# A change to a kernel

A Trainium2 kernel in Tile for eight cores. Each change is traced through the code before it is run; then its result is given, and at the end why.

## The inputs

From the reference program:

~~~python
D_MODEL = 1024
BATCH = 1
SEQ = 512
DEPTH = 1
HGRN_HEADS = 8
HGRN_DK = 128
HGRN_DV = 128
HGRN_WIDTH = HGRN_HEADS * HGRN_DK
HGRN_CHUNK = 64
CONV_CH = D_MODEL // 2
CONV_WIDTH = 31
N_EXPERTS = 16
N_GROUPS = 4
EXPERTS_PER_GROUP = N_EXPERTS // N_GROUPS
TOP_K = 2
EXPERT_FF = 512
IN_COLS = 4 * HGRN_WIDTH + 2 * CONV_CH + 2 * D_MODEL
EPS = 1e-6
kernel_name = "hgrn2_conformer_gated_moe_adaln"
_drawn_inputs = setup_float32
def setup_float32(seed: int = 0) -> dict:
    key = jax.random.key(0)
    ks = jax.random.split(key, 24)
    f32 = jnp.float32
    def nrm(k, shape, scale):
        return jax.random.normal(k, shape, f32) * scale
    H_DV = HGRN_HEADS * HGRN_DV
    return {
        "x": nrm(ks[0], (BATCH, SEQ, D_MODEL), 1.0),
        "c": nrm(ks[1], (BATCH, D_MODEL), 1.0),
        "w_ada": nrm(ks[2], (DEPTH, D_MODEL, 6 * D_MODEL), 0.5 * D_MODEL ** -0.5),
        "b_ada": nrm(ks[3], (DEPTH, 6 * D_MODEL), 0.02),
        "norm_mix_g": 1.0 + nrm(ks[4], (DEPTH, D_MODEL), 0.02),
        "w_in": nrm(ks[5], (DEPTH, D_MODEL, IN_COLS), D_MODEL ** -0.5),
        "hgrn_lb_logits": nrm(ks[6], (DEPTH, HGRN_WIDTH), 0.5),
        "hgrn_onorm_g": 1.0 + nrm(ks[7], (DEPTH, HGRN_HEADS, HGRN_DV), 0.02),
        "w_o_hgrn": nrm(ks[8], (DEPTH, H_DV, D_MODEL), H_DV ** -0.5),
        "conv_w": nrm(ks[9], (DEPTH, CONV_WIDTH, CONV_CH), CONV_WIDTH ** -0.5),
        "conv_b": nrm(ks[10], (DEPTH, CONV_CH), 0.02),
        "conv_ln_g": 1.0 + nrm(ks[11], (DEPTH, CONV_CH), 0.02),
        "conv_ln_b": nrm(ks[12], (DEPTH, CONV_CH), 0.02),
        "w_o_conv": nrm(ks[13], (DEPTH, CONV_CH, D_MODEL), CONV_CH ** -0.5),
        "w_out": nrm(ks[14], (DEPTH, D_MODEL, D_MODEL), D_MODEL ** -0.5),
        "norm_ffn_g": 1.0 + nrm(ks[15], (DEPTH, D_MODEL), 0.02),
        "w_router": nrm(ks[16], (D_MODEL, N_EXPERTS), D_MODEL ** -0.5),
        "router_bias": nrm(ks[17], (N_EXPERTS,), 0.01),
        "w_gate_e": nrm(ks[18], (DEPTH, N_EXPERTS, D_MODEL, EXPERT_FF), D_MODEL ** -0.5),
        "w_up_e": nrm(ks[19], (DEPTH, N_EXPERTS, D_MODEL, EXPERT_FF), D_MODEL ** -0.5),
        "w_down_e": nrm(ks[20], (DEPTH, N_EXPERTS, EXPERT_FF, D_MODEL), EXPERT_FF ** -0.5),
        "final_norm_g": 1.0 + nrm(ks[21], (D_MODEL,), 0.02),
    }
def setup_float32(seed=0):
    import zlib
    import numpy as np
    out = dict(_drawn_inputs(seed))
    spreads = {}
    factors = {'norm_mix_g': 4.899,
     'hgrn_onorm_g': 22.958,
     'conv_b': 34.136,
     'conv_ln_g': 51.424,
     'conv_ln_b': 64.0,
     'final_norm_g': 7.608,
     'norm_ffn_g': 8.0,
     'router_bias': 8.0}
    for name, (base, spread) in spreads.items():
        noise = np.random.default_rng([zlib.crc32(name.encode()), seed]).standard_normal(out[name].shape)
        drawn = base * np.exp(spread * noise) if base else spread * noise
        out[name] = __import__('jax').numpy.asarray(drawn.astype(out[name].dtype))
    for name, factor in factors.items():
        out[name] = (out[name] * factor).astype(out[name].dtype)
    return out
def setup_inputs():
    return {k: jnp.asarray(v).astype(jnp.bfloat16) for k, v in setup_float32(0).items()}
~~~

## The kernel

This version passes the check below. Parts that the changes do not touch are left out, as marked.

~~~python
import numpy as np
from concourse import mybir
import concourse.bass as bass
BF = mybir.dt.bfloat16
F16 = mybir.dt.float16
F32 = mybir.dt.float32
FR = mybir.dt.float32r
AF = mybir.ActivationFunctionType
OP = mybir.AluOpType
AX = mybir.AxisListType
GROUPS = [list(range(8))]
EPS = 1e-6
def input_shard_spec():
    a8 = ("core_a", "core_b", "hbm")
    return {
        "w_gate_e": (None, a8, None, None),
        "w_up_e": (None, a8, None, None),
        "w_down_e": (None, a8, None, None),
    }
def _consts():
    u = np.arange(128)[:, None]
    t = np.arange(128)[None, :]
    mats = [(u == t)]
    for h in (2, 4, 8, 16, 32, 64):
        r = (t // (2 * h)) * 2 * h + h - 1
        mats.append(((t > r) & (u > r) & (u <= t)) | ((t <= r) & (u > t) & (u <= r)))
    mats.append(u <= t)
    mats.append(u > t)
    mats.append(np.ones((128, 128), bool))
    masks = [(u == t)]
    for h in (1, 2, 4, 8, 16, 32, 64):
        m = (u // (2 * h) == t // (2 * h)) & (u % (2 * h) < h) & (t % (2 * h) >= h)
        masks.append(m[:, (np.arange(128) % (2 * h)) >= h])
    id2 = (u % 64) == np.arange(64)[None, :]
    mats = np.concatenate(mats, 1)
    masks = np.concatenate(masks, 1)
    return mats.astype(np.float16), masks.astype(np.float16), id2.astype(np.float16)
def kernel(tc, ins, outs):
    ET = mybir.EngineType
    sb_cm = tc.sbuf_pool(name="sb", bufs=1)
    wk2_cm = tc.sbuf_pool(name="wk2", bufs=2)
    ps_cm = tc.psum_pool(name="ps", bufs=1)
    with sb_cm as sb, wk2_cm as wk2, ps_cm as ps:
        with tc.manual_schedule(engines={ET.PE, ET.Activation, ET.DVE, ET.SP, ET.Pool}):
            _body(tc, ins, outs, sb, wk2, ps)
def _body(tc, ins, outs, sb, wk2, ps):
    nc = tc.nc
    V, A, G, PE, SP = nc.vector, nc.scalar, nc.gpsimd, nc.tensor, nc.sync
    out = outs[0]
    mats_np, masks_np, id2_np = _consts()
    mats_d = nc.inline_tensor(mats_np, name="c_mats")
    masks_d = nc.inline_tensor(masks_np, name="c_masks")
    id2_d = nc.inline_tensor(id2_np, name="c_id2")
    NB = {"F": 3, "D": 2, "S": 2, "O": 1}
    def bank(tag, dtype=F32, shape=(128, 512)):
        return ps.tile(list(shape), dtype, name="bank" + tag, tag="bank" + tag, bufs=NB[tag])
    bulk = []
    def ld(o, i, paced=True, depth=2):
        ins_ = SP.dma_start(out=o, in_=i)
        if paced:
            if len(bulk) >= depth:
                tc.add_manual_dep(ins_.ins, bulk[-depth].ins.name,
                                  mybir.DependencyInfo(mybir.DependencyClass.Sync, mybir.DependencyReason.DATA),
                                  reason="pace")
            bulk.append(ins_)
        return ins_
    win, w_ada, x = ins["w_in"], ins["w_ada"], ins["x"]
    xt = sb.tile([128, 4, 1024], BF, name="xt")
    for j in range(2):
        A.dma_start(out=xt[:, j], in_=x[0, j * 128 : (j + 1) * 128, :])
    crow = sb.tile([16, 128], BF, name="crow")
    SP.dma_start(out=crow[0:8, :], in_=ins["c"][0].rearrange("(k f) -> k f", f=128))
    SP.dma_start(out=crow[8:16, :], in_=ins["norm_mix_g"][0].rearrange("(k f) -> k f", f=128))
    pid = SP.partition_id()
    bada1 = sb.tile([1, 256], BF, name="bada1")
    SP.dma_start(out=bada1[:], in_=ins["b_ada"][0:1, bass.ds(pid * 256, 256)])
    wada1 = sb.tile([128, 8, 256], BF, name="wada1")
    SP.dma_start(out=wada1[:], in_=w_ada[0, :, bass.ds(pid * 256, 256)].rearrange("(k p) c -> p k c", p=128))
    W = sb.tile([128, 8, 7, 128], BF, name="W")
    def ldw(slot, col, n=128, off=0, **kw):
        ld(W[:, :, slot, off : off + n],
           win[0, :, bass.ds(pid * n + col, n)].rearrange("(k p) c -> p k c", p=128), **kw)
    for j in range(2, 4):
        SP.dma_start(out=xt[:, j], in_=x[0, j * 128 : (j + 1) * 128, :])
    rows = sb.tile([32, 128], BF, name="rows")
    rowon = sb.tile([1, 128], BF, name="rowon")
    rows2 = sb.tile([33, 128], BF, name="rows2")
    G.memset(rows2[:], 0.0)
    rows3 = sb.tile([16, 64], BF, name="rows3")
    mats = sb.tile([128, 10, 128], F16, name="mats")
    masks = sb.tile([128, 576], F16, name="masks")
    id2 = sb.tile([128, 64], F16, name="id2")
# ... lines 93 to 110 left out
    bada2 = sb.tile([1, 512], BF, name="bada2")
# ... lines 112 to 114 left out
    wada2 = sb.tile([128, 8, 512], BF, name="wada2")
# ... lines 116 to 118 left out
    onesb = sb.tile([128, 128], BF, name="onesb")
    V.memset(onesb[:], 1.0)
    eps_t = sb.tile([128, 2], F32, name="eps_t")
    V.memset(eps_t[:, 0:1], EPS)
    V.memset(eps_t[:, 1:2], 512 * EPS)
    ones = sb.tile([128, 128], F16, name="ones")
    V.memset(ones[:], 1.0)
    identb_t = sb.tile([128, 128], BF, name="identb")
    G.affine_select(identb_t[:], onesb[:], pattern=[[-1, 128]], compare_op=OP.is_equal, fill=0.0, base=0, channel_multiplier=1)
    identb = identb_t[:]
    ident_t = sb.tile([128, 128], F16, name="ident")
    G.affine_select(ident_t[:], ones[:], pattern=[[-1, 128]], compare_op=OP.is_equal, fill=0.0, base=0, channel_multiplier=1)
    ident = ident_t[:]
    U = sb.tile([128, 272], F16, name="U")
    G.memset(U[:], 0.0)
    onem = sb.tile([64, 64], FR, name="onem")
# ... lines 135 to 137 left out
    ce = sb.tile([128, 8], F32, name="ce")
# ... lines 139 to 141 left out
    cact = sb.tile([128, 8], F16, name="cact")
    V.tensor_tensor(cact[:], pr[:, 0:8], ce[:], OP.mult)
    gmix = sb.tile([128, 8], F32, name="gmix")
    V.tensor_copy(gmix[:], pr[:, 8:16])
    def matvec(wt, btile, n):
        p = bank("F", F32, (128, n))
        for j in range(n):
            for k in range(8):
                PE.matmul(p[:, j : j + 1], lhsT=wt[:, k, j * 128 : (j + 1) * 128], rhs=cact[:, k : k + 1],
                          start=(k == 0), stop=False)
            PE.matmul(p[:, j : j + 1], lhsT=btile[0:1, j * 128 : (j + 1) * 128], rhs=ones[0:1, 0:1],
                      start=False, stop=True)
        return p
    m1s = sb.tile([128, 2], F32, name="m1s")
    m1 = sb.tile([128, 8, 2], F32, name="m1")
    m2 = sb.tile([128, 8, 4], F32, name="m2")
    uo = sb.tile([64, 8, 2, 32], FR, name="uo")
    oo = sb.tile([128, 8, 64], F16, name="oo")
    gates = sb.tile([128, 2, 8, 64], F32, name="gates")
# ... lines 161 to 163 left out
    def xchg(dst, src, **how):
        r = c1.sems[c1n[0]]
        c1n[0] += 1
        inc = c1.remote_dma_broadcast_einops(dst, src, remote_sem=r, **how)
        c1.wait_inc(r, inc, acquire=[dst])
    ss = sb.tile([128, 4], F32, name="ss")
    lr = sb.tile([128, 4], F32, name="lr")
    rx = sb.tile([128, 4], F32, name="rx")
    rxh = sb.tile([128, 4], BF, name="rxh")
    rxl = sb.tile([128, 4], F32, name="rxl")
    dg = sb.tile([128, 4, 2, 128], BF, name="dg")
    hT = sb.tile([128, 8, 512], FR, name="hT")
    def stat(j):
        junk = wk2.tile([128, 1024], BF, name="junk", tag="junk")
        if j % 2 == 0:
            A.activation(junk[:], xt[:, j], AF.Square, accum_out=ss[:, j : j + 1])
        else:
            V.scalar_tensor_tensor(junk[:], xt[:, j], 1.0, xt[:, j], OP.mult, OP.mult, accum_out=ss[:, j : j + 1])
    def rstd(jp):
        c2 = slice(2 * jp, 2 * jp + 2)
        A.activation(lr[:, c2], ss[:, c2], AF.Ln, scale=1.0 / 1024, bias=eps_t[:, 0:1])
        A.activation(rx[:, c2], lr[:, c2], AF.Exp, scale=-0.5)
        V.tensor_copy(rxh[:, c2], rx[:, c2])
        V.tensor_tensor(rxl[:, c2], rx[:, c2], rxh[:, c2], OP.subtract)
        for j in (2 * jp, 2 * jp + 1):
            V.tensor_scalar_mul(dg[:, j, 0, :], identb, rx[:, j : j + 1])
            V.tensor_scalar_mul(dg[:, j, 1, :], identb, rxl[:, j : j + 1])
    def xT(jp, tags):
        banks = [bank(t, F32, (128, 2, 2, 128)) for t in tags]
        for k in range(8):
            for jj in range(2):
                j = 2 * jp + jj
                for s_ in range(2):
                    PE.matmul(banks[k // 2][:, k % 2, jj, :], lhsT=xt[:, j, k * 128 : (k + 1) * 128], rhs=dg[:, j, s_, :],
                              start=(k % 2 == 0 and jj == 0 and s_ == 0), stop=(s_ == 1), skip_group_check=True)
        return banks
# ... lines 200 to 205 left out
    W32 = sb.tile([128, 8, 7, 128], FR, name="W32")
# ... lines 207 to 215 left out
    A1 = sb.tile([128, 8], F32, name="A1")
# ... lines 217 to 226 left out
    def tok_proj(js):
        for k in range(8):
            for j in js:
                PE.matmul(pfi[j // 2][:, (j % 2) * 256 : (j % 2) * 256 + 256], lhsT=hT[:, k, j * 128 : (j + 1) * 128],
                          rhs=W32[:, k, 0:2, :], start=(k == 0 and j % 2 == 0), stop=(k == 7), skip_group_check=True)
# ... lines 232 to 234 left out
    for half, tg_ in enumerate(("xt", "W")):
        w_ = sb.tile([64, 4, 1024], BF, name=f"woc{half}", tag=tg_)
        woc.append(w_)
    who = sb.tile([128, 8, 1024], BF, name="who")
    wout = sb.tile([128, 8, 1024], BF, name="wout")
    xo = sb.tile([64, 1024], BF, name="xo")
# ... lines 241 to 245 left out
    wrb = sb.tile([128, 8, 16], BF, name="wrb")
    ld(wrb[:], ins["w_router"].rearrange("(k p) e -> p k e", p=128), paced=False)
    rb = sb.tile([64, 16], BF, name="rb")
    ld(rb[:], ins["router_bias"][:].partition_broadcast(64), paced=False)
    for h in range(4):
        ld(wout[:, 2 * h : 2 * h + 2], ins["w_out"][0, h * 256 : h * 256 + 256, :].rearrange("(r p) c -> p r c", p=128))
    esel_np = np.zeros((8, 16, 2, 128), np.float16)
    for r in range(8):
        for j in range(2):
            esel_np[r, 2 * r + j, j, :] = 1
    esel_d = nc.inline_tensor(esel_np.reshape(8, 16, 256), name="c_esel")
    tri_np = np.tile(np.tril(np.ones((4, 4)), -1).reshape(1, 16), (64, 1)).astype(np.float32)
    tri_d = nc.inline_tensor(tri_np, name="c_tri")
    esel = sb.tile([16, 2, 128], F16, name="esel")
    tri = sb.tile([64, 16], F32, name="tri")
    ld(esel[:], esel_d[bass.ds(pid, 1), :, :].rearrange("o e (j p) -> (o e) j p", j=2), paced=False)
    ld(tri[:], tri_d[:, :], paced=False)
    sp = sb.tile([128, 4, 128], F16, name="sp")
    vv = sb.tile([128, 4, 128], F16, name="vv")
    def fi(jj, w):
        return pfi[jj][:].rearrange("p (j w c) -> p j w c", j=2, w=2)[:, :, w, :]
    def logf_part(jj):
        cl = wk2.tile([128, 2, 128], F32, name="t1", tag="t1")
        V.tensor_scalar(cl[:], fi(jj, 0), -85.0, None, OP.max)
        A.activation(cl[:], cl[:], AF.Exp, scale=-1.0)
        A.activation(sp[:, jj * 2 : jj * 2 + 2, :], cl[:], AF.Ln, bias=1.0)
    def vv_part(jj):
        t2 = wk2.tile([128, 2, 128], F32, name="t2", tag="t2")
        A.activation(t2[:], fi(jj, 1), AF.Tanh, scale=0.5)
        V.scalar_tensor_tensor(vv[:, jj * 2 : jj * 2 + 2, :], t2[:], 1.0, fi(jj, 1), OP.add, OP.mult)
    def proj_mm(p, slot, ks):
        for k in ks:
            PE.matmul(p[:], lhsT=W32[:, k, slot, :], rhs=hT[:, k, :], start=(k == 0), stop=(k == 7))
    qT = sb.tile([128, 512], FR, name="qT")
    kT = sb.tile([128, 512], FR, name="kT")
    po = bank("O")
    def decay(terms):
        p = bank("D")
        for j in range(4):
            for n, (src, m) in enumerate(terms[j]):
                PE.matmul(p[:, j * 128 : (j + 1) * 128], lhsT=sp[:, src, :],
                          rhs=(ident if m == 0 else mats[:, m, :]),
                          start=(n == 0), stop=(n == len(terms[j]) - 1))
        return p
# ... lines 290 to 295 left out
    total = 4 + 4 + 6 * 4 + 2 + 2
    def omm(s, tcols, P_):
        PE.matmul(tcols, lhsT=vv[:, s, :], rhs=P_, start=(nmm[0] == 0), stop=(nmm[0] == total - 1),
                  skip_group_check=True)
        nmm[0] += 1
    dps, Xs, Ps, Es, sps = {}, {}, {}, {}, {}
    def D(l):
        dps[l] = decay(terms[l])
    def E(l):
        Es[l] = wk2.tile([128, 512], F32, name="E", tag="E", bufs=3)
        A.activation(Es[l][:], dps[l][:], AF.Exp, scale=-1.0)
    def halves(t, h):
        v = t[:].rearrange("p (b two h) -> p b two h", two=2, h=h)
        return v[:, :, 0, :], v[:, :, 1, :]
    def X(l, first=None):
        Xt = wk2.tile([128, 512], F16, name="X", tag="X", bufs=3)
        Xs[l] = Xt
        h = 1 << l
        x0_, x1_ = halves(Xt, h)
        e0_, e1_ = halves(Es[l], h)
        (first or G).tensor_tensor(x0_, halves(kT, h)[0], e0_, OP.mult)
        V.tensor_tensor(x1_, halves(qT, h)[1], e1_, OP.mult)
    def second(ap, l, j):
        h = 1 << l
        return ap[:, j * 128 : (j + 1) * 128].rearrange("p (b two h) -> p b two h", two=2, h=h)[:, :, 1, :]
    def S(l):
        p = bank("S")
        sps[l] = p
        for j in range(4):
            c = slice(j * 128, (j + 1) * 128)
            if l == "d":
                PE.matmul(p[:, c], lhsT=kT[:, c], rhs=qT[:, c], start=True, stop=True)
            elif l <= 6:
                PE.matmul(p[:, j * 64 : j * 64 + 64], lhsT=(kT if l == 0 else Xs[l])[:, c], rhs=second(Xs[l], l, j),
                          start=True, stop=True)
        if l == 7:
            for b in range(2):
                PE.matmul(p[:, b * 128 : (b + 1) * 128], lhsT=Xs[l][:, b * 256 : b * 256 + 128],
                          rhs=Xs[l][:, b * 256 + 128 : b * 256 + 256], start=True, stop=True)
        if l == 8:
            for s_ in range(2):
                PE.matmul(p[:, s_ * 256 : (s_ + 1) * 256], lhsT=Xs[l][:, s_ * 128 : (s_ + 1) * 128],
                          rhs=Xs[l][:, 256:512], start=True, stop=True)
    def P(l):
        p = sps[l]
        if l == "d":
            t = wk2.tile([128, 4, 128], F16, name="Pd", tag="Pd", bufs=1)
            V.tensor_tensor(t[:], p[:].rearrange("p (j t) -> p j t", j=4),
                            masks[:, 0:128].unsqueeze(1).to_broadcast([128, 4, 128]), OP.mult)
        elif l <= 6:
            t = wk2.tile([128, 4, 64], F16, name="P", tag="P")
            V.tensor_tensor(t[:], p[:, 0:256].rearrange("p (j t) -> p j t", j=4),
                            masks[:, 128 + l * 64 : 192 + l * 64].unsqueeze(1).to_broadcast([128, 4, 64]), OP.mult)
        elif l == 7:
            t = wk2.tile([128, 2, 128], F16, name="P7", tag="P")
            V.tensor_copy(t[:], p[:, 0:256].rearrange("p (j t) -> p j t", j=2))
        else:
            t = wk2.tile([128, 2, 256], F16, name="P8", tag="Pd", bufs=1)
            V.tensor_copy(t[:], p[:].rearrange("p (j t) -> p j t", j=2))
        Ps[l] = t
    def O(l):
        t = Ps[l]
        if l == "d":
            for j in range(4):
                omm(j, po[:, j * 128 : (j + 1) * 128], t[:, j, :])
        elif l <= 6:
            for j in range(4):
                omm(j, second(po, l, j), t[:, j, :])
        elif l == 7:
            for b in range(2):
                omm(2 * b, po[:, b * 256 + 128 : b * 256 + 256], t[:, b, :])
        else:
            for s_ in range(2):
                omm(s_, po[:, 256:512], t[:, s_, :])
# ... lines 370 to 375 left out
    wT = sb.tile([128, 34], F32, name="wT")
    V.tensor_copy(wT[:], pr2[:])
    cdiag = sb.tile([128, 16, 2, 64], F16, name="cdiag")
    G.memset(cdiag[0:64, 0:1, 1, :], 0.0)
    cd = [(0, 0, 0, 16, 0), (1, 1, 0, 16, 0), (1, 0, 0, 16, 1), (0, 1, 1, 16, 1)]
    def cdiag_part(i, eng):
        q, p_, d0, d1, w0 = cd[i]
        q_ = slice(q * 64, q * 64 + 64)
        n = d1 - d0
        eng.tensor_tensor(cdiag[q_, d0:d1, p_, :], id2[q_].unsqueeze(1).to_broadcast([64, n, 64]),
                          wT[q_, w0 : w0 + 2 * n : 2].unsqueeze(2).to_broadcast([64, n, 64]), OP.mult)
# ... lines 387 to 398 left out
    X0 = sb.tile([128, 512], FR, name="X0")
    Xs[0] = X0
    V.tensor_tensor(halves(X0, 1)[1], halves(qT, 1)[1], halves(Es[0], 1)[1], OP.mult)
    cdiag_part(0, G)
    cdiag_part(1, G)
# ... lines 404 to 409 left out
    tb = sb.tile([64, 512], F32, name="tb")
    A.activation(tb[:], pcab[64:128, :], AF.Tanh, scale=0.5)
    E(2)
    P("d")
# ... lines 414 to 440 left out
    sog = sb.tile([128, 512], F32, name="sog")
    A.activation(sog[:], pog[:], AF.Tanh, scale=0.5)
    S(3)
    pc = bank("F", F32, (128, 256))
    def conv_mm(rng):
        for i in rng:
            PE.matmul(pc[:], lhsT=cdiag[:, i].rearrange("p a b -> p (a b)"), rhs=U[:, i : i + 256],
                      start=(i == 0), stop=(i == 15))
# ... lines 449 to 462 left out
    us = sb.tile([128, 256], FR, name="us")
    V.tensor_scalar(us[:], pc[:], 0.5, wT[:, 32:33], OP.mult, OP.add)
    for p_ in range(2):
        xchg(uo[:, :, p_, :], us[p_ * 64 : p_ * 64 + 64, :].rearrange("p (s t) -> p s t", s=8),
             rearrange="R p S t -> S p R t")
    S(5)
# ... lines 469 to 490 left out
    cols = sb.tile([128, 34], F32, name="cols")
# ... lines 492 to 496 left out
    sq = sb.tile([128, 512], BF, name="sq")
    rn = sb.tile([128, 512], F32, name="rn", tag="X0")
    og = sb.tile([128, 512], F16, name="og")
    pss = bank("S")
    TH = [slice(0, 256), slice(256, 512)]
    def o_sq(h):
        A.activation(sq[:, h], po[:, h], AF.Square)
        V.tensor_tensor(sog[:, h], sog[:, h], po[:, h], OP.mult)
    def o_fin(h):
        PE.matmul(pss[:, h], lhsT=onesb[:], rhs=sq[:, h], start=True, stop=True)
        A.activation(rn[:, h], pss[:, h], AF.Ln, scale=1.0 / 128, bias=eps_t[:, 1:2])
        A.activation(rn[:, h], rn[:, h], AF.Exp, scale=-0.5)
        V.scalar_tensor_tensor(og[:, h], sog[:, h], gon, rn[:, h], OP.mult, OP.mult)
# ... lines 510 to 516 left out
    uc = sb.tile([64, 8, 64], F32, name="uc")
# ... lines 518 to 521 left out
    V.tensor_tensor(uc[:], uof, pm[:].unsqueeze(1).to_broadcast([64, 8, 64]), OP.add)
    usq = sb.tile([64, 8, 64], BF, name="usq")
# ... lines 524 to 528 left out
    ru = sb.tile([64, 64], F32, name="ru")
# ... lines 530 to 534 left out
    gsend = sb.tile([128, 2, 512], F32, name="gsend")
    def gate(g, p):
        A.activation(gsend[:, g], p[:], AF.Tanh, scale=0.5)
        V.tensor_scalar(gsend[:, g], gsend[:, g], 0.5 / (1 + g), 0.5 / (1 + g), OP.mult, OP.add)
        xchg(gates[:, g], gsend[:, g].rearrange("p (s t) -> p s t", s=8), rearrange="R p S t -> S p R t")
# ... lines 540 to 543 left out
    ut = sb.tile([64, 8, 64], F32, name="ut")
# ... lines 545 to 547 left out
    uf = sb.tile([64, 8, 64], F16, name="uf")
# ... lines 549 to 552 left out
    m2s = sb.tile([128, 4], F32, name="m2s")
# ... lines 554 to 558 left out
    def bc(v, n=8):
        return v.unsqueeze(2).to_broadcast([128, n, 64])
    def bt(v, n=8):
        return v.unsqueeze(1).to_broadcast([128, n, 64])
    H = [slice(0, 4), slice(4, 8)]
# ... lines 564 to 566 left out
    xoT = sb.tile([128, 8, 64], BF, name="xoT")
# ... lines 568 to 570 left out
    ma = sb.tile([128, 8, 64], F32, name="ma")
    mb = sb.tile([128, 8, 64], F32, name="mb")
    mg = sb.tile([128, 8, 64], F16, name="mg")
# ... lines 574 to 585 left out
    A2 = sb.tile([128, 8], F32, name="A2")
    V.scalar_tensor_tensor(A2[:], m2f[:, 16:24], 1.0, gffn, OP.add, OP.mult)
    wr = sb.tile([128, 8, 16], FR, name="wr")
# ... lines 589 to 595 left out
    x2 = sb.tile([128, 8, 64], F32, name="x2")
    sqx = sb.tile([128, 8, 64], BF, name="sqx", tag="sq")
# ... lines 598 to 601 left out
    def rms_finish(s_, pq_):
        for k in range(8):
            PE.matmul(pq_[:], lhsT=onesb[:], rhs=s_[:, k, :], start=(k == 0), stop=(k == 7))
        rr_ = wk2.tile([128, 64], F32, name="rr", tag="rr")
        A.activation(rr_[:], pq_[:], AF.Ln, scale=1.0 / 1024, bias=eps_t[:, 0:1])
        A.activation(rr_[:], rr_[:], AF.Exp, scale=-0.5)
        return rr_
    xa = sb.tile([128, 8, 64], F32, name="xa", tag="ma")
    V.tensor_tensor(xa[:], x2[:], bc(A2[:]), OP.mult)
    rr = rms_finish(sqx, bank("D", F32, (128, 64)))
    def allgather(dst, src, pattern):
        with tc.collective(replica_groups=GROUPS, shared_outs=[dst], sems=1) as cc:
            (r,) = cc.sems
            inc = cc.remote_dma_broadcast_einops(dst, src, remote_sem=r, repeat=pattern)
            cc.wait_inc(r, inc, acquire=[dst])
    def alltoall(dst, src, pattern):
        with tc.collective(replica_groups=GROUPS, shared_outs=[dst], sems=1) as cc:
            (r,) = cc.sems
            inc = cc.remote_dma_broadcast_einops(dst, src, remote_sem=r, rearrange=pattern)
            cc.wait_inc(r, inc, acquire=[dst])
    wg = sb.tile([128, 2, 8, 512], BF, name="wg", tag="W32")
    wu = sb.tile([128, 2, 8, 512], BF, name="wu", tag="hT")
    wd = sb.tile([128, 2, 4, 1024], BF, name="wd", tag="who")
    for e in range(2):
        for h in range(2):
            ld(wg[:, e, h * 4 : h * 4 + 4], ins["w_gate_e"][0, e, h * 512 : h * 512 + 512, :].rearrange("(k p) f -> p k f", p=128))
        for h in range(2):
            ld(wu[:, e, h * 4 : h * 4 + 4], ins["w_up_e"][0, e, h * 512 : h * 512 + 512, :].rearrange("(k p) f -> p k f", p=128))
    for e in range(2):
        for h in range(2):
            ld(wd[:, e, h * 2 : h * 2 + 2], ins["w_down_e"][0, e, h * 256 : h * 256 + 256, :].rearrange("(k p) f -> p k f", p=128))
    h2r = sb.tile([128, 8, 64], FR, name="h2r")
    h2 = sb.tile([128, 8, 64], F16, name="h2")
    h2T = [sb.tile([128, 4, 8, 64], F16, name=f"h2T{i}", tag=("gsend" if i == 0 else "wada1")) for i in range(2)]
    for i, h in enumerate(H):
        V.tensor_tensor(xa[:, h], xa[:, h], bt(rr[:], 4), OP.mult)
        V.tensor_tensor(h2r[:, h], xa[:, h], bc(sh2[:, h], 4), OP.add)
        A.copy(h2[:, h], h2r[:, h])
        allgather(h2T[i][:], h2[:, h], "R p k t -> S p k R t")
# ... lines 641 to 643 left out
    sc = sb.tile([64, 16], F32, name="sc")
# ... lines 645 to 647 left out
    sel = sb.tile([64, 16], F32, name="sel")
    V.tensor_tensor(sel[:], sc[:], rb[:], OP.add)
    def rank(v, ng):
        aj = v.unsqueeze(2).to_broadcast([64, ng, 4, 4])
        ai = v.unsqueeze(3).to_broadcast([64, ng, 4, 4])
        gt = sb.tile([64, ng, 4, 4], F32, name=f"gt{ng}")
        eq = sb.tile([64, ng, 4, 4], F32, name=f"eq{ng}")
# ... lines 655 to 659 left out
        cnt = sb.tile([64, ng, 4], F32, name=f"cnt{ng}")
# ... lines 661 to 664 left out
    m = sb.tile([64, 4, 4], F32, name="m")
    V.tensor_scalar(m[:], cnt[:], 1.5, None, OP.is_lt)
    sm = sb.tile([64, 4, 4], F32, name="sm")
    V.tensor_tensor(sm[:], sel3, m[:], OP.mult)
    gs = sb.tile([64, 1, 4], F32, name="gs")
    V.tensor_reduce(gs[:, 0, :], sm[:], axis=AX.X, op=OP.add)
    cnt2 = rank(gs[:], 1)
    gm = sb.tile([64, 4], F32, name="gm")
# ... lines 673 to 675 left out
    wsum = sb.tile([64, 1], F32, name="wsum")
    V.tensor_reduce(wsum[:], m[:].rearrange("p g i -> p (g i)"), axis=AX.X, op=OP.add)
    V.reciprocal(wsum[:], wsum[:])
    comb = sb.tile([64, 16], F16, name="comb")
# ... lines 680 to 682 left out
    cts = sb.tile([16, 64], F16, name="cts")
    V.tensor_copy(cts[:], pct[:])
    combT = sb.tile([16, 8, 64], F16, name="combT")
    allgather(combT[:], cts[:], "R e t -> S e R t")
    A.preload_act_table_set("silu_and_others")
    a_all = sb.tile([128, 8, 512], BF, name="a_all", tag="wada2")
    x2h = sb.tile([128, 8, 64], F16, name="x2h")
    G.tensor_copy(x2h[:], x2[:])
    cyc = ["F", "F", "F", "D", "D", "S", "S"]
    ci = [0]
    def nxt():
        ci[0] += 1
        return bank(cyc[(ci[0] - 1) % 7])
    def hrhs(k):
        return h2T[k // 4][:, k % 4].rearrange("p r t -> p (r t)")
    cbt = []
    for e in range(2):
        for f in range(4):
            pg, pu = nxt(), nxt()
            for k in range(8):
                PE.matmul(pg[:], lhsT=wg[:, e, k, f * 128 : (f + 1) * 128], rhs=hrhs(k), start=(k == 0), stop=(k == 7))
            for k in range(8):
                PE.matmul(pu[:], lhsT=wu[:, e, k, f * 128 : (f + 1) * 128], rhs=hrhs(k), start=(k == 0), stop=(k == 7))
            if f == 0:
                pcb_ = nxt()
                PE.matmul(pcb_[:], lhsT=esel[:, e, :], rhs=combT[:].rearrange("e r t -> e (r t)"), start=True, stop=True)
                cb_ = wk2.tile([128, 512], F16, name="cb_", tag="cb_")
                A.copy(cb_[:], pcb_[:])
                cbt.append(cb_)
            sg = wk2.tile([128, 512], BF, name="sg", tag="sg")
            A.activation(sg[:], pg[:], AF.Silu)
            sg2 = wk2.tile([128, 512], BF, name="sg2", tag="sg2")
            V.tensor_tensor(sg2[:], sg[:], pu[:], OP.mult)
            V.tensor_tensor(a_all[:, e * 4 + f, :], sg2[:], cbt[e][:], OP.mult)
    A.preload_act_table_set("natural_log_exp_and_others")
    yTt = sb.tile([128, 2, 4, 512], BF, name="yTt", tag="W")
    yRt = sb.tile([128, 2, 8, 4, 64], BF, name="yRt", tag="xt")
    yT = [yTt[:, i] for i in range(2)]
    yR = [yRt[:, i] for i in range(2)]
    px3 = bank("O")
    for i in range(2):
        for d in range(4 * i, 4 * i + 4):
            p = nxt()
            for ef_ in range(8):
                PE.matmul(p[:], lhsT=wd[:, ef_ // 4, ef_ % 4, d * 128 : (d + 1) * 128], rhs=a_all[:, ef_, :],
                          start=(ef_ == 0), stop=(ef_ == 7))
            if d % 2 == 0:
                V.tensor_scalar_mul(yT[i][:, d % 4, :], p[:], g2[:, d : d + 1])
            else:
                A.mul(yT[i][:, d % 4, :], p[:], g2[:, d : d + 1])
        alltoall(yR[i], yT[i].rearrange("p k (s t) -> p k s t", s=8), "R p k S t -> S p R k t")
    sq3 = sb.tile([128, 8, 64], BF, name="sq3")
    x3 = sb.tile([128, 8, 64], F32, name="x3", tag="uc")
    px3v = px3[:].rearrange("p (k t) -> p k t", k=8)
    for i, h in enumerate(H):
        cs = slice(i * 256, i * 256 + 256)
# ... lines 739 to 746 left out
    ofin = sb.tile([128, 8, 64], BF, name="ofin")
    pot = bank("F", BF, (64, 8, 128))
    oall = [sb.tile([64, 8, 512], BF, name=f"oall{i}", tag=("wout" if i == 0 else "W32")) for i in range(2)]
    orow = [sb.tile([64, 512], BF, name=f"orow{i}") for i in range(2)]
    for i, h in enumerate(H):
        V.tensor_tensor(ofin[:, h], x3[:, h], bt(rr[:], 4), OP.mult)
        for d in range(4 * i, 4 * i + 4):
            PE.transpose(pot[:, d, :], ofin[:, d, :], identb)
        A.copy(orow[i][:], pot[:, h].rearrange("p k c -> p (k c)"))
        allgather(oall[i][:], orow[i][:], "R p f -> S p R f")
        SP.dma_start(out=out[0, :, i * 512 : i * 512 + 512].rearrange("(r p) f -> p r f", r=8), in_=oall[i][:])
~~~

## The check

Each version is built for the chip and then run in the instruction-level simulator with its race detector on. The run must end, and the outputs must be finite and agree with the reference within bounds. A version can fail by a data race, a semaphore race, a deadlock, NaN or inf, wrong values, a read of memory that it has not written, or a refusal by the build. The simulator fills memory that was never written with NaN and refuses most reads of bytes that still belong to an earlier tile. Tile gives a tile its slot at its first write; tiles of one tag take their slots in the order in which the code first writes them, while other ready work may be reordered; a deadlock over slots is found when the kernel is built.

## Change 1, to the kernel above

~~~diff
--- before.py
+++ after.py
@@ -11,12 +11,7 @@
 GROUPS = [list(range(8))]
 EPS = 1e-6
 def input_shard_spec():
-    a8 = ("core_a", "core_b", "hbm")
-    return {
-        "w_gate_e": (None, a8, None, None),
-        "w_up_e": (None, a8, None, None),
-        "w_down_e": (None, a8, None, None),
-    }
+    return {}
 def _consts():
     u = np.arange(128)[:, None]
     t = np.arange(128)[None, :]
@@ -51,6 +46,8 @@
     mats_d = nc.inline_tensor(mats_np, name="c_mats")
     masks_d = nc.inline_tensor(masks_np, name="c_masks")
     id2_d = nc.inline_tensor(id2_np, name="c_id2")
+    hg_cm = tc.sbuf_pool(name="hg", bufs=1)
+    hg = hg_cm.__enter__()
     NB = {"F": 3, "D": 2, "S": 2, "O": 1}
     def bank(tag, dtype=F32, shape=(128, 512)):
         return ps.tile(list(shape), dtype, name="bank" + tag, tag="bank" + tag, bufs=NB[tag])
@@ -88,7 +85,7 @@
     G.memset(rows2[:], 0.0)
     rows3 = sb.tile([16, 64], BF, name="rows3")
     mats = sb.tile([128, 10, 128], F16, name="mats")
-    masks = sb.tile([128, 576], F16, name="masks")
+    masks = hg.tile([128, 576], F16, name="masks")
     id2 = sb.tile([128, 64], F16, name="id2")
     ldw(0, 1024)
     ldw(1, 2048)
@@ -129,7 +126,7 @@
     ident_t = sb.tile([128, 128], F16, name="ident")
     G.affine_select(ident_t[:], ones[:], pattern=[[-1, 128]], compare_op=OP.is_equal, fill=0.0, base=0, channel_multiplier=1)
     ident = ident_t[:]
-    U = sb.tile([128, 272], F16, name="U")
+    U = hg.tile([128, 272], F16, name="U")
     G.memset(U[:], 0.0)
     onem = sb.tile([64, 64], FR, name="onem")
     G.memset(onem[:].bitcast(F32), -1.0 / 512)
@@ -171,10 +168,10 @@
     rx = sb.tile([128, 4], F32, name="rx")
     rxh = sb.tile([128, 4], BF, name="rxh")
     rxl = sb.tile([128, 4], F32, name="rxl")
-    dg = sb.tile([128, 4, 2, 128], BF, name="dg")
+    dg = hg.tile([128, 4, 2, 128], BF, name="dg")
     hT = sb.tile([128, 8, 512], FR, name="hT")
     def stat(j):
-        junk = wk2.tile([128, 1024], BF, name="junk", tag="junk")
+        junk = hg.tile([128, 1024], BF, name="junk", tag="junk", bufs=2)
         if j % 2 == 0:
             A.activation(junk[:], xt[:, j], AF.Square, accum_out=ss[:, j : j + 1])
         else:
@@ -249,35 +246,41 @@
     ld(rb[:], ins["router_bias"][:].partition_broadcast(64), paced=False)
     for h in range(4):
         ld(wout[:, 2 * h : 2 * h + 2], ins["w_out"][0, h * 256 : h * 256 + 256, :].rearrange("(r p) c -> p r c", p=128))
-    esel_np = np.zeros((8, 16, 2, 128), np.float16)
+    esel_np = np.zeros((8, 16, 2), np.float16)
     for r in range(8):
-        for j in range(2):
-            esel_np[r, 2 * r + j, j, :] = 1
-    esel_d = nc.inline_tensor(esel_np.reshape(8, 16, 256), name="c_esel")
+        esel_np[r, r, 0] = 1
+        esel_np[r, r + 8, 1] = 1
+    esel_d = nc.inline_tensor(esel_np, name="c_esel")
+    iota_d = nc.inline_tensor(np.arange(1, 513, dtype=np.float16), name="c_iota")
+    icol_d = nc.inline_tensor((np.arange(128)[:, None] + 128 * np.arange(4)[None, :] + 1).astype(np.float32), name="c_icol")
     tri_np = np.tile(np.tril(np.ones((4, 4)), -1).reshape(1, 16), (64, 1)).astype(np.float32)
     tri_d = nc.inline_tensor(tri_np, name="c_tri")
-    esel = sb.tile([16, 2, 128], F16, name="esel")
+    esel = sb.tile([16, 2], F16, name="esel")
+    iota = sb.tile([128, 512], F16, name="iota")
+    icol = sb.tile([128, 4], F32, name="icol")
+    ld(iota[:], iota_d[:].partition_broadcast(128), paced=False)
+    ld(icol[:], icol_d[:, :], paced=False)
     tri = sb.tile([64, 16], F32, name="tri")
-    ld(esel[:], esel_d[bass.ds(pid, 1), :, :].rearrange("o e (j p) -> (o e) j p", j=2), paced=False)
+    ld(esel[:], esel_d[bass.ds(pid, 1), :, :].rearrange("o e j -> (o e) j"), paced=False)
     ld(tri[:], tri_d[:, :], paced=False)
-    sp = sb.tile([128, 4, 128], F16, name="sp")
-    vv = sb.tile([128, 4, 128], F16, name="vv")
+    sp = hg.tile([128, 4, 128], F16, name="sp")
+    vv = hg.tile([128, 4, 128], F16, name="vv")
     def fi(jj, w):
         return pfi[jj][:].rearrange("p (j w c) -> p j w c", j=2, w=2)[:, :, w, :]
     def logf_part(jj):
-        cl = wk2.tile([128, 2, 128], F32, name="t1", tag="t1")
+        cl = hg.tile([128, 2, 128], F32, name="t1", tag="t1", bufs=2)
         V.tensor_scalar(cl[:], fi(jj, 0), -85.0, None, OP.max)
         A.activation(cl[:], cl[:], AF.Exp, scale=-1.0)
         A.activation(sp[:, jj * 2 : jj * 2 + 2, :], cl[:], AF.Ln, bias=1.0)
     def vv_part(jj):
-        t2 = wk2.tile([128, 2, 128], F32, name="t2", tag="t2")
+        t2 = hg.tile([128, 2, 128], F32, name="t2", tag="t2", bufs=2)
         A.activation(t2[:], fi(jj, 1), AF.Tanh, scale=0.5)
         V.scalar_tensor_tensor(vv[:, jj * 2 : jj * 2 + 2, :], t2[:], 1.0, fi(jj, 1), OP.add, OP.mult)
     def proj_mm(p, slot, ks):
         for k in ks:
             PE.matmul(p[:], lhsT=W32[:, k, slot, :], rhs=hT[:, k, :], start=(k == 0), stop=(k == 7))
-    qT = sb.tile([128, 512], FR, name="qT")
-    kT = sb.tile([128, 512], FR, name="kT")
+    qT = hg.tile([128, 512], FR, name="qT")
+    kT = hg.tile([128, 512], FR, name="kT")
     po = bank("O")
     def decay(terms):
         p = bank("D")
@@ -302,13 +305,13 @@
     def D(l):
         dps[l] = decay(terms[l])
     def E(l):
-        Es[l] = wk2.tile([128, 512], F32, name="E", tag="E", bufs=3)
+        Es[l] = hg.tile([128, 512], F32, name="E", tag="E", bufs=3)
         A.activation(Es[l][:], dps[l][:], AF.Exp, scale=-1.0)
     def halves(t, h):
         v = t[:].rearrange("p (b two h) -> p b two h", two=2, h=h)
         return v[:, :, 0, :], v[:, :, 1, :]
     def X(l, first=None):
-        Xt = wk2.tile([128, 512], F16, name="X", tag="X", bufs=3)
+        Xt = hg.tile([128, 512], F16, name="X", tag="X", bufs=3)
         Xs[l] = Xt
         h = 1 << l
         x0_, x1_ = halves(Xt, h)
@@ -339,18 +342,18 @@
     def P(l):
         p = sps[l]
         if l == "d":
-            t = wk2.tile([128, 4, 128], F16, name="Pd", tag="Pd", bufs=1)
+            t = hg.tile([128, 4, 128], F16, name="Pd", tag="Pd", bufs=1)
             V.tensor_tensor(t[:], p[:].rearrange("p (j t) -> p j t", j=4),
                             masks[:, 0:128].unsqueeze(1).to_broadcast([128, 4, 128]), OP.mult)
         elif l <= 6:
-            t = wk2.tile([128, 4, 64], F16, name="P", tag="P")
+            t = hg.tile([128, 4, 64], F16, name="P", tag="P", bufs=2)
             V.tensor_tensor(t[:], p[:, 0:256].rearrange("p (j t) -> p j t", j=4),
                             masks[:, 128 + l * 64 : 192 + l * 64].unsqueeze(1).to_broadcast([128, 4, 64]), OP.mult)
         elif l == 7:
-            t = wk2.tile([128, 2, 128], F16, name="P7", tag="P")
+            t = hg.tile([128, 2, 128], F16, name="P7", tag="P", bufs=2)
             V.tensor_copy(t[:], p[:, 0:256].rearrange("p (j t) -> p j t", j=2))
         else:
-            t = wk2.tile([128, 2, 256], F16, name="P8", tag="Pd", bufs=1)
+            t = hg.tile([128, 2, 256], F16, name="P8", tag="Pd", bufs=1)
             V.tensor_copy(t[:], p[:].rearrange("p (j t) -> p j t", j=2))
         Ps[l] = t
     def O(l):
@@ -375,7 +378,7 @@
     logf_part(1)
     wT = sb.tile([128, 34], F32, name="wT")
     V.tensor_copy(wT[:], pr2[:])
-    cdiag = sb.tile([128, 16, 2, 64], F16, name="cdiag")
+    cdiag = hg.tile([128, 16, 2, 64], F16, name="cdiag")
     G.memset(cdiag[0:64, 0:1, 1, :], 0.0)
     cd = [(0, 0, 0, 16, 0), (1, 1, 0, 16, 0), (1, 0, 0, 16, 1), (0, 1, 1, 16, 1)]
     def cdiag_part(i, eng):
@@ -396,7 +399,7 @@
     A.preload_act_table_set("exp_and_others")
     vv_part(0)
     vv_part(1)
-    X0 = sb.tile([128, 512], FR, name="X0")
+    X0 = hg.tile([128, 512], FR, name="X0")
     Xs[0] = X0
     V.tensor_tensor(halves(X0, 1)[1], halves(qT, 1)[1], halves(Es[0], 1)[1], OP.mult)
     cdiag_part(0, G)
@@ -407,7 +410,7 @@
     D(2)
     S("d")
     S(0)
-    tb = sb.tile([64, 512], F32, name="tb")
+    tb = hg.tile([64, 512], F32, name="tb")
     A.activation(tb[:], pcab[64:128, :], AF.Tanh, scale=0.5)
     E(2)
     P("d")
@@ -438,7 +441,7 @@
     O(1)
     D(5)
     E(5)
-    sog = sb.tile([128, 512], F32, name="sog")
+    sog = hg.tile([128, 512], F32, name="sog")
     A.activation(sog[:], pog[:], AF.Tanh, scale=0.5)
     S(3)
     pc = bank("F", F32, (128, 256))
@@ -460,7 +463,7 @@
     O(3)
     D(7)
     E(7)
-    us = sb.tile([128, 256], FR, name="us")
+    us = hg.tile([128, 256], FR, name="us")
     V.tensor_scalar(us[:], pc[:], 0.5, wT[:, 32:33], OP.mult, OP.add)
     for p_ in range(2):
         xchg(uo[:, :, p_, :], us[p_ * 64 : p_ * 64 + 64, :].rearrange("p (s t) -> p s t", s=8),
@@ -495,7 +498,7 @@
     V.tensor_copy(cols[0:64, 16:32], pr[0:64, 16:32])
     gffn, gfin, gon, lng, lnb = cols[:, 0:8], cols[:, 8:16], cols[:, 32:33], cols[0:64, 16:24], cols[0:64, 24:32]
     sq = sb.tile([128, 512], BF, name="sq")
-    rn = sb.tile([128, 512], F32, name="rn", tag="X0")
+    rn = hg.tile([128, 512], F32, name="rn", tag="X0")
     og = sb.tile([128, 512], F16, name="og")
     pss = bank("S")
     TH = [slice(0, 256), slice(256, 512)]
@@ -519,6 +522,7 @@
     o_fin(TH[0])
     o_fin(TH[1])
     xchg(oo[:], og[:].rearrange("p (s t) -> p s t", s=8), rearrange="R p S t -> S p R t")
+    hg_cm.__exit__(None, None, None)
     V.tensor_tensor(uc[:], uof, pm[:].unsqueeze(1).to_broadcast([64, 8, 64]), OP.add)
     usq = sb.tile([64, 8, 64], BF, name="usq")
     A.activation(usq[:], uc[:], AF.Square)
@@ -622,17 +626,20 @@
     wg = sb.tile([128, 2, 8, 512], BF, name="wg", tag="W32")
     wu = sb.tile([128, 2, 8, 512], BF, name="wu", tag="hT")
     wd = sb.tile([128, 2, 4, 1024], BF, name="wd", tag="who")
+    def expert(w_, e):
+        return ins[w_][0, bass.ds(pid + 8 * e, 1)]
+    for e in range(2):
+        for w_, n_ in ((wg, "w_gate_e"), (wu, "w_up_e")):
+            for h in range(2):
+                ld(w_[:, e, h * 4 : h * 4 + 4],
+                   expert(n_, e)[:, h * 512 : h * 512 + 512, :].rearrange("o (k p) f -> p (o k) f", p=128))
     for e in range(2):
         for h in range(2):
-            ld(wg[:, e, h * 4 : h * 4 + 4], ins["w_gate_e"][0, e, h * 512 : h * 512 + 512, :].rearrange("(k p) f -> p k f", p=128))
-        for h in range(2):
-            ld(wu[:, e, h * 4 : h * 4 + 4], ins["w_up_e"][0, e, h * 512 : h * 512 + 512, :].rearrange("(k p) f -> p k f", p=128))
-    for e in range(2):
-        for h in range(2):
-            ld(wd[:, e, h * 2 : h * 2 + 2], ins["w_down_e"][0, e, h * 256 : h * 256 + 256, :].rearrange("(k p) f -> p k f", p=128))
+            ld(wd[:, e, h * 2 : h * 2 + 2],
+               expert("w_down_e", e)[:, h * 256 : h * 256 + 256, :].rearrange("o (k p) f -> p (o k) f", p=128))
     h2r = sb.tile([128, 8, 64], FR, name="h2r")
-    h2 = sb.tile([128, 8, 64], F16, name="h2")
-    h2T = [sb.tile([128, 4, 8, 64], F16, name=f"h2T{i}", tag=("gsend" if i == 0 else "wada1")) for i in range(2)]
+    h2 = sb.tile([128, 8, 64], BF, name="h2")
+    h2T = [sb.tile([128, 4, 8, 64], BF, name=f"h2T{i}", tag=("gsend" if i == 0 else "wada1")) for i in range(2)]
     for i, h in enumerate(H):
         V.tensor_tensor(xa[:, h], xa[:, h], bt(rr[:], 4), OP.mult)
         V.tensor_tensor(h2r[:, h], xa[:, h], bc(sh2[:, h], 4), OP.add)
@@ -684,53 +691,141 @@
     V.tensor_copy(cts[:], pct[:])
     combT = sb.tile([16, 8, 64], F16, name="combT")
     allgather(combT[:], cts[:], "R e t -> S e R t")
+    mo_cm = tc.sbuf_pool(name="mo", bufs=1)
+    mo = mo_cm.__enter__()
+    cyc = ["F", "D", "F", "S", "F", "D", "S"]
+    ci = [0]
+    def nxt(dt=F32, shape=(128, 512)):
+        ci[0] += 1
+        return bank(cyc[(ci[0] - 1) % 7], dt, shape)
+    h2tok = sb.tile([128, 4, 1024], BF, name="h2tok", tag="wada2")
+    for i in range(2):
+        for c in range(4):
+            pt = nxt(BF, (128, 512))
+            for k in range(4):
+                PE.transpose(pt[:, k * 128 : (k + 1) * 128], h2T[i][:, k, 2 * c : 2 * c + 2, :].rearrange("p r t -> p (r t)"), identb)
+            A.copy(h2tok[:, c, i * 512 : i * 512 + 512], pt[:])
     A.preload_act_table_set("silu_and_others")
-    a_all = sb.tile([128, 8, 512], BF, name="a_all", tag="wada2")
     x2h = sb.tile([128, 8, 64], F16, name="x2h")
     G.tensor_copy(x2h[:], x2[:])
-    cyc = ["F", "F", "F", "D", "D", "S", "S"]
-    ci = [0]
-    def nxt():
-        ci[0] += 1
-        return bank(cyc[(ci[0] - 1) % 7])
-    def hrhs(k):
-        return h2T[k // 4][:, k % 4].rearrange("p r t -> p (r t)")
-    cbt = []
+    sgs = [mo.tile([128, 512], BF, name=f"sg{e}") for e in range(2)]
+    for t_ in sgs:
+        G.memset(t_[:], 0.0)
+    ctf = combT[:].rearrange("e r t -> e (r t)")
+    pcc = bank("O", F32, (128, 4, 10))
+    for c in range(4):
+        PE.matmul(pcc[:, c, 0:2], lhsT=ctf[:, c * 128 : (c + 1) * 128], rhs=esel[:], start=(c == 0), stop=True,
+                  skip_group_check=True)
+    mk = sb.tile([128, 4, 2], F16, name="mk")
+    V.tensor_scalar(mk[:], pcc[:, :, 0:2], 0.0, None, OP.is_gt)
+    cmb = sb.tile([128, 4, 2], F16, name="cmb")
+    V.tensor_copy(cmb[:], pcc[:, :, 0:2])
+    prk = bank("D", F32, (128, 5, 2))
+    for c in range(5):
+        for c2 in range(min(c + 1, 4)):
+            PE.matmul(prk[:, c, :], lhsT=(mats[:, 7, :] if c2 == c else ones[:]), rhs=mk[:, c2, :],
+                      start=(c == 0), stop=(c2 == min(c, 3)), skip_group_check=True)
+    slf = sb.tile([128, 4, 2], F32, name="slf")
+    V.tensor_tensor(slf[:], prk[:, 0:4, :], mk[:], OP.mult)
+    cnt32 = sb.tile([1, 8], mybir.dt.int32, name="cnt32")
+    fl = sb.tile([1, 2, 3], F32, name="fl")
+    V.tensor_scalar(cnt32[0:1, 0:2], prk[0:1, 4, :], 1.0, None, OP.max)
+    V.tensor_tensor(fl[:], prk[0:1, 4, :].unsqueeze(2).to_broadcast([1, 2, 3]),
+                    iota[0:1, 127:511:128].unsqueeze(1).to_broadcast([1, 2, 3]), OP.is_gt)
+    V.tensor_scalar(cnt32[0:1, 2:8], fl[:].rearrange("p a b -> p (a b)"), 511.0, 1.0, OP.mult, OP.add)
+    P_ = sb.tile([128, 4, 2, 512], BF, name="Pg", tag="W")
+    for e in range(2):
+        for c in range(4):
+            V.tensor_scalar(P_[:, c, e, :], iota[:], slf[:, c, e : e + 1], None, OP.is_equal)
+    slh = sb.tile([128, 4, 2], F16, name="slh")
+    G.tensor_copy(slh[:], slf[:])
+    def dyn(eng, base, idx):
+        out_ = []
+        for n, i in enumerate(idx):
+            v = eng.value_load(cnt32[0:1, i : i + 1], min_val=1, max_val=512)
+            r = eng.shape_register(base + n)
+            eng.move_shape([r], [[(1, v)]])
+            out_.append(r)
+        return out_
+    pn = dyn(PE, 0, (0, 1))
+    an = dyn(A, 0, (0,))
+    vn = dyn(V, 0, (1,))
+    hs_t = sb.tile([128, 2, 8, 512], BF, name="hs", tag="wout")
+    hs = [hs_t[:, e] for e in range(2)]
+    for k in range(8):
+        for e in range(2):
+            p = nxt()
+            for c in range(4):
+                PE.matmul(p[:].shape_from_register(pn[e]), lhsT=h2tok[:, c, k * 128 : (k + 1) * 128],
+                          rhs=P_[:, c, e, :].shape_from_register(pn[e]), start=(c == 0), stop=(c == 3))
+            if e == 0:
+                A.activation(hs[e][:, k, :].shape_from_register(an[0]), p[:].shape_from_register(an[0]), AF.Copy)
+            else:
+                V.tensor_copy(hs[e][:, k, :].shape_from_register(vn[0]), p[:].shape_from_register(vn[0]))
+    pcs = bank("O", F32, (128, 8))
+    for e in range(2):
+        for c in range(4):
+            for t_ in range(4):
+                PE.matmul(pcs[:, e * 4 + c : e * 4 + c + 1], lhsT=P_[:, t_, e, c * 128 : (c + 1) * 128], rhs=cmb[:, t_, e : e + 1],
+                          start=(e == 0 and c == 0 and t_ == 0), stop=(t_ == 3), skip_group_check=True)
+    cs = sb.tile([128, 8], F32, name="cs")
+    V.tensor_copy(cs[:], pcs[:])
+    PT = mo.tile([128, 2, 4, 512], BF, name="PT")
+    for e in range(2):
+        pr_ = nxt()
+        for c in range(4):
+            PE.matmul(pr_[:, c * 128 : (c + 1) * 128], lhsT=slh[:, c, e : e + 1].to_broadcast([128, 128]), rhs=ident,
+                      start=(c == 0), stop=True, skip_group_check=True)
+        slr = mo.tile([128, 512], F16, name=f"slr{e}")
+        A.copy(slr[:], pr_[:])
+        for c in range(4):
+            V.tensor_scalar(PT[:, e, c, :], slr[:], icol[:, c : c + 1], None, OP.is_equal)
+    a_ = [mo.tile([128, 4, 512], BF, name=f"a{e}") for e in range(2)]
     for e in range(2):
         for f in range(4):
             pg, pu = nxt(), nxt()
-            for k in range(8):
-                PE.matmul(pg[:], lhsT=wg[:, e, k, f * 128 : (f + 1) * 128], rhs=hrhs(k), start=(k == 0), stop=(k == 7))
-            for k in range(8):
-                PE.matmul(pu[:], lhsT=wu[:, e, k, f * 128 : (f + 1) * 128], rhs=hrhs(k), start=(k == 0), stop=(k == 7))
-            if f == 0:
-                pcb_ = nxt()
-                PE.matmul(pcb_[:], lhsT=esel[:, e, :], rhs=combT[:].rearrange("e r t -> e (r t)"), start=True, stop=True)
-                cb_ = wk2.tile([128, 512], F16, name="cb_", tag="cb_")
-                A.copy(cb_[:], pcb_[:])
-                cbt.append(cb_)
-            sg = wk2.tile([128, 512], BF, name="sg", tag="sg")
-            A.activation(sg[:], pg[:], AF.Silu)
-            sg2 = wk2.tile([128, 512], BF, name="sg2", tag="sg2")
-            V.tensor_tensor(sg2[:], sg[:], pu[:], OP.mult)
-            V.tensor_tensor(a_all[:, e * 4 + f, :], sg2[:], cbt[e][:], OP.mult)
+            for w_, p in ((wg, pg), (wu, pu)):
+                for k in range(8):
+                    PE.matmul(p[:].shape_from_register(pn[e]), lhsT=w_[:, e, k, f * 128 : (f + 1) * 128],
+                              rhs=hs[e][:, k, :].shape_from_register(pn[e]), start=(k == 0), stop=(k == 7))
+            A.activation(sgs[e][:].shape_from_register(an[0]) if e == 0 else sgs[e][:],
+                         pg[:].shape_from_register(an[0]) if e == 0 else pg[:], AF.Silu)
+            V.tensor_tensor(a_[e][:, f, :], sgs[e][:], pu[:], OP.mult)
     A.preload_act_table_set("natural_log_exp_and_others")
-    yTt = sb.tile([128, 2, 4, 512], BF, name="yTt", tag="W")
+    pfl = dyn(PE, 2, range(2, 8))
+    afl = dyn(A, 1, range(2, 8))
+    vfl = dyn(V, 1, range(2, 8))
+    ys = mo.tile([128, 2, 4, 1024], BF, name="ys")
+    G.memset(ys[:, :, 1:4, :], 0.0)
+    def fit(ap, regs, e, c):
+        return ap if c == 0 else ap.shape_from_register(regs[e * 3 + c - 1])
+    order = [(0, 0), (1, 0)] + [(e, c) for c in range(1, 4) for e in range(2)]
+    for e, c in order:
+        for h in range(2):
+            p = nxt()
+            for f in range(4):
+                PE.matmul(fit(p[:], pfl, e, c), lhsT=a_[e][:, f, c * 128 : (c + 1) * 128],
+                          rhs=fit(wd[:, e, f, h * 512 : h * 512 + 512], pfl, e, c), start=(f == 0), stop=(f == 3))
+            o_ = ys[:, e, c, h * 512 : h * 512 + 512]
+            if h == 0:
+                A.activation(fit(o_, afl, e, c), fit(p[:], afl, e, c), AF.Copy, scale=cs[:, e * 4 + c : e * 4 + c + 1])
+            else:
+                V.tensor_scalar(fit(o_, vfl, e, c), fit(p[:], vfl, e, c), cs[:, e * 4 + c : e * 4 + c + 1], None, OP.mult)
+    yT = [sb.tile([128, 4, 512], BF, name=f"yT{i}", tag=("gsend" if i == 0 else "wada1")) for i in range(2)]
     yRt = sb.tile([128, 2, 8, 4, 64], BF, name="yRt", tag="xt")
-    yT = [yTt[:, i] for i in range(2)]
     yR = [yRt[:, i] for i in range(2)]
     px3 = bank("O")
     for i in range(2):
         for d in range(4 * i, 4 * i + 4):
             p = nxt()
-            for ef_ in range(8):
-                PE.matmul(p[:], lhsT=wd[:, ef_ // 4, ef_ % 4, d * 128 : (d + 1) * 128], rhs=a_all[:, ef_, :],
-                          start=(ef_ == 0), stop=(ef_ == 7))
+            for n, (e, c) in enumerate(order):
+                PE.matmul(fit(p[:], pfl, e, c), lhsT=ys[:, e, c, d * 128 : (d + 1) * 128],
+                          rhs=fit(PT[:, e, c, :], pfl, e, c), start=(n == 0), stop=(n == 7))
             if d % 2 == 0:
                 V.tensor_scalar_mul(yT[i][:, d % 4, :], p[:], g2[:, d : d + 1])
             else:
                 A.mul(yT[i][:, d % 4, :], p[:], g2[:, d : d + 1])
-        alltoall(yR[i], yT[i].rearrange("p k (s t) -> p k s t", s=8), "R p k S t -> S p R k t")
+        alltoall(yR[i], yT[i][:].rearrange("p k (s t) -> p k s t", s=8), "R p k S t -> S p R k t")
     sq3 = sb.tile([128, 8, 64], BF, name="sq3")
     x3 = sb.tile([128, 8, 64], F32, name="x3", tag="uc")
     px3v = px3[:].rearrange("p (k t) -> p k t", k=8)
@@ -746,7 +841,7 @@
     rr = rms_finish(sq3, bank("D", F32, (128, 64)))
     ofin = sb.tile([128, 8, 64], BF, name="ofin")
     pot = bank("F", BF, (64, 8, 128))
-    oall = [sb.tile([64, 8, 512], BF, name=f"oall{i}", tag=("wout" if i == 0 else "W32")) for i in range(2)]
+    oall = [sb.tile([64, 8, 512], BF, name=f"oall{i}", tag=("wada2" if i == 0 else "W")) for i in range(2)]
     orow = [sb.tile([64, 512], BF, name=f"orow{i}") for i in range(2)]
     for i, h in enumerate(H):
         V.tensor_tensor(ofin[:, h], x3[:, h], bt(rr[:], 4), OP.mult)
@@ -755,3 +850,4 @@
         A.copy(orow[i][:], pot[:, h].rearrange("p k c -> p (k c)"))
         allgather(oall[i][:], orow[i][:], "R p f -> S p R f")
         SP.dma_start(out=out[0, :, i * 512 : i * 512 + 512].rearrange("(r p) f -> p r f", r=8), in_=oall[i][:])
+    mo_cm.__exit__(None, None, None)
~~~

### Trace

**Step 1. The hunks, in order.**
- `input_shard_spec` becomes empty, so expert weights arrive whole.
- New pool `hg` (bufs=1) takes masks, U, dg, junk, sp, vv, t1, t2, qT, kT, E, X, Pd, P, cdiag, X0/rn, tb, sog and us. It is closed after the `oo` exchange.
- `esel` shrinks to [16, 2]. `iota` and `icol` are new constants.
- Expert loads index `pid + 8 * e`. h2 and h2T turn BF.
- Pool `mo` opens and `nxt` gets a new bank cycle. h2tok takes tag wada2, Pg takes W, hs takes wout.
- Routing counts go to registers through `cnt32`, and shapes come from registers in matmuls, copies and activations.
- New sgs, PT, slr, a_ and ys; yT moves to gsend/wada1; oall moves to wada2/W.

**Step 2. Do the expert index and the selector agree?** `esel_np[r, r, 0] = 1` and `esel_np[r, r + 8, 1] = 1` pick experts r and r+8. `ins[w_][0, bass.ds(pid + 8 * e, 1)]` loads pid and pid+8. For core 3 both give 3 and 11. The empty shard spec leaves all 16 experts addressable, and pid+8 is at most 15. Settled.

**Step 3. Space and tags.** The tiles in `hg` sum to 40608 bytes per partition (E 6144, X 3072, junk 4096, cdiag 4096, and so on). `mo` has sg 2048, PT 8192, slr 2048, a_ 8192 and ys 16384, 36864 in all. `hg` closes before `mo` opens, and cb_, sg and sg2 leave wk2 (6144), while sb gains iota (1024) and small tiles. The tags hold: hs 16384 in wout 16384, Pg 8192 in W 14336, h2tok 8192 in wada2 8192, yT 4096 in gsend and wada1, oall 8192 in wada2 and W. Space does not grow noticeably.

**Step 4. Slot order.** h2T[0] (gsend) is read last by the transposes into `pt`, and yT[0] is written much later. h2tok is read last by the hs matmuls, and oall[0] comes at the end. P_ is read last by `pcs`, before oall[1]. No later tile's first write is needed by its predecessor's reader, so no cycle shows.

**Step 5. Ranks and counts.** `pcc` uses start only at c=0; the Trainium skill's page on PSUM says this clears the bits of the whole bank in the written quadrants, so c=1..3 overwrite. In `prk`, c=0 starts with `mats[:, 7, :]`, which is u <= t. c=1 adds ones@mk[0] and mats@mk[1]; c=4 takes `ones` four times, giving the total. `slf` is a 1-based rank, 0 where unselected. `iota` holds 1..512, so zero matches nothing. `iota[0:1, 127:511:128]` is 128, 256, 384. `cnt32` columns 2..7 are 512 or 1, ordered e*3+c-1, as `fit` indexes them. The values are sound.

**Step 6. Operands.** h2T and identb are both BF and `pt` is BF, 1024 bytes, one bank. `cmb` F16 against P_ BF are 16-bit operands. V ops on `prk` take one PSUM input each. GpSimd touches only SBUF: `slh`, sgs, ys. The name `cs` becomes a slice in the `px3` loop, after its readers in the ys loop. Legal as printed.

**Step 7. Gather, first and last trip.** Let n be the count for expert e. With 512 tokens, two per token over 16 experts averages 64 if two experts are kept per token; the rank lines are left out in part, but `m` uses `cnt < 1.5` and a group mask. For n=64, the hs matmuls write p columns 0..63; the copies read and write 0..63 with registers holding the same count. hs columns 64..511 stay unwritten. Later reads are `hs[e][:, k, :].shape_from_register(pn[e])`, again 64. For k=0 and k=7 alike, that pair is consistent.

**Step 8. Does every read of pg and pu stop at n?** Both are written by `PE.matmul(p[:].shape_from_register(pn[e]), ...)`, so columns 0..n-1 only. At e=0 the activation reads `pg[:].shape_from_register(an[0])`, matching; sgs[0] was zeroed in full. Next comes `V.tensor_tensor(a_[e][:, f, :], sgs[e][:], pu[:], OP.mult)`: `pu[:]` has no register and covers 512 columns. At f=0, n=64, columns 64..511 of that bank were not written by this `pu`. They hold what an earlier tile put there, for instance a `pr_` or a gather p. At e=1 even `pg[:]` is read in full by Silu.

**Step 9. Is that harmless in value?** At e=0 the tail is 0 times stale data. At e=1 it is silu(stale) times stale. For those slots P_ has no one, so `cs` is 0 and PT rows are zero; `ys` rows come out 0 as long as the leftovers are finite. The banks were filled earlier (decay, S("d"), projections), so infinities or never-written NaN are not evident. Numerically the design tolerates leftovers. The stated check does not: it refuses a read of bytes that still belong to an earlier tile, and nothing rewrites columns 64..511 under `pu`'s name. A full count of n=512 would avoid it, which is not to be expected for every expert on eight cores.

**Step 10. The remaining places.** In the ys loop, c=0 writes all of p and reads all of it. For c>=1 with flag 1, one column is written and one read by `fit`, and `G.memset(ys[:, :, 1:4, :], 0.0)` supplies the rest. In the combine, n=0 is (0, 0), full width with start, so every column of p is written before `yT` reads it. a_ is written at full width, so its stationary reads are covered. sgs, PT and slr are full too. Only `pg` at e=1 and `pu` at both e reach past their writes.

**Step 11. Weighing.** Routing, space, slots and the combine hold. The full-width read of a bank written for n columns occurs at the first f trip of e=0 on every schedule. The open point is whether the simulator's ownership follows the runtime extent of the matmul write or the static 512-column extent; the Trainium skill does not say. By runtime extent the read would be refused, and that is the expected result; wrong values are unlikely because `cs` and PT zero the tail.

Verdict before the run: it reads memory that it has not written, or goes out of bounds (chance of passing: 38 in 100).

### Result

The version read memory that it had not written, or went out of bounds.

~~~text
concourse.bass_interp.WorkerFailure: Worker process crashed during simulation: 1 (exit code 1), 2 (exit code 1), 3 (exit code 1), 4 (exit code 1), 5 (exit code 1), 6 (exit code 1), 7 (exit code 1), 8 (exit code 1)
Worker 1 raised RuntimeError: Attempt to read data for psum tensor bankS_1452 (id: 82) accessed memory that's potentially conflicting with
- bankS_678 (line 53, id: 38)
- bankS_1185 (line 53, id: 58)
~~~

## Trying a fix

Step 8 found it: `pu[:]` at e=0, f=0 is the 28th `nxt()`, an S bank, hence the S tile bankS_1452 (id 82). Past the count, its columns still belong to older S tiles, bankS_678 (id 38) and bankS_1185 (id 58). Full-width `pg[:]` at e=1 is alike.

~~~diff
--- before.py
+++ after.py
@@ -710,5 +710,6 @@
     G.tensor_copy(x2h[:], x2[:])
     sgs = [mo.tile([128, 512], BF, name=f"sg{e}") for e in range(2)]
-    for t_ in sgs:
+    ups = [mo.tile([128, 512], BF, name=f"up{e}") for e in range(2)]
+    for t_ in sgs + ups:
         G.memset(t_[:], 0.0)
     ctf = combT[:].rearrange("e r t -> e (r t)")
@@ -789,7 +790,12 @@
                     PE.matmul(p[:].shape_from_register(pn[e]), lhsT=w_[:, e, k, f * 128 : (f + 1) * 128],
                               rhs=hs[e][:, k, :].shape_from_register(pn[e]), start=(k == 0), stop=(k == 7))
-            A.activation(sgs[e][:].shape_from_register(an[0]) if e == 0 else sgs[e][:],
-                         pg[:].shape_from_register(an[0]) if e == 0 else pg[:], AF.Silu)
-            V.tensor_tensor(a_[e][:, f, :], sgs[e][:], pu[:], OP.mult)
+            if e == 0:
+                A.activation(sgs[e][:].shape_from_register(an[0]), pg[:].shape_from_register(an[0]), AF.Silu)
+                A.activation(ups[e][:].shape_from_register(an[0]), pu[:].shape_from_register(an[0]), AF.Copy)
+            else:
+                V.tensor_copy(sgs[e][:].shape_from_register(vn[0]), pg[:].shape_from_register(vn[0]))
+                V.tensor_copy(ups[e][:].shape_from_register(vn[0]), pu[:].shape_from_register(vn[0]))
+                A.activation(sgs[e][:], sgs[e][:], AF.Silu)
+            V.tensor_tensor(a_[e][:, f, :], sgs[e][:], ups[e][:], OP.mult)
     A.preload_act_table_set("natural_log_exp_and_others")
     pfl = dyn(PE, 2, range(2, 8))
~~~

Every read of `pg` and `pu` now stops at the count its matmuls used, with registers already loaded on that engine. Both SBUF factors are zero past the count, and Silu of 0 is 0, so `a_` is still written in full. The two tiles add 2048 bytes to 36864, under the 40608 of `hg`. One more bf16 rounding should stay within bounds. A later fault in the `ys` or combine loops, never reached so far, is the main risk. Chance of passing: 77 in 100.

The patched version passed the check.

The run confirms that the check passes once both PSUM reads stop at the count. It does not show that each of the two arms was needed; neither was tried alone, and the patched version was not run on a chip. The patch cures the fault. The forecast's "One more bf16 rounding" holds at e=0 only: at e=1 `pg` is also rounded before Silu. At e=1 Silu now also waits for VectorE's copy of `pg`.

## Why change 1 failed

The deciding rule is the check's stated ban on reading an earlier tile's bytes, and the message shows that ownership follows the runtime width. Before the change the matmuls wrote all 512 columns of `pu`, so the full-width multiply read only its own tile.

The owners fit a count. From call 7 of `nxt` to call 28 there are 21 `nxt` tiles plus `pcc`, `prk` and `pcs`: 24, exactly the gap between the ids of the read tile and the newer owner. That owner is likely the BF `pt` of call 7, 1024 bytes; the older S tile likely owns the rest.

On a chip the tail would be harmless while the leftovers are finite. Slots past n have no one in `P_` or `PT`, so `cs` is 0.

The trace in hindsight. Step 8 decided it: `pu[:]` has no register and is read over 512 columns. Step 7's consistent gather reads and step 9's zero tail agree with the code.

Step 8's guess at the owner, "for instance a `pr_` or a gather p", does not match worker 1's message. The `pr_` of e=0 is call 25, likely on the other S slot, and that of e=1 is on F. The ids point to the `pt` of call 7. The gather tiles that likely had this slot, calls 14 and 21, are not in the message.

The byte sums of step 3 recount correctly: 40608, 36864 and 6144.

The result settles step 11's doubt: ownership follows the register's width. Step 7's average of 64 leaned on the partly left-out rank lines. Step 10's other places stand unchanged in the patched version, which passed.

To carry over. When a matmul's output is narrowed by `shape_from_register`, check, operand by operand and for every expert, that every later read of that PSUM tile stays within the columns that the tile's own writes have covered (the combine's full-width first matmul covers all 512), even where the tail is multiplied by zero afterwards.
